# A change to a kernel

A Trainium2 kernel in Tile for eight cores. Each change is traced through the code before it is run; then its result is given, and at the end why.

## The inputs

From the reference program:

~~~python
D_MODEL = 2048
BATCH = 1
SEQ = 256
DEPTH = 1
HEAD_DIM = 128
LRU_BLOCKS = 6
LRU_BD = 128
LRU_W = LRU_BLOCKS * LRU_BD
LRU_C = 8.0
CONV_W = 4
SWA_HEADS = 6
SWA_W = SWA_HEADS * HEAD_DIM
DILATED_PATTERNS = ((128, 1), (512, 4), (2048, 16))
SB_HEADS = 4
SB_W = SB_HEADS * HEAD_DIM
MIX_W = LRU_W + SWA_W + SB_W
IN_W = 2 * LRU_W + 3 * SWA_W + 3 * SB_W
Q_BLOCK = 128
REL_BUCKETS = 32
REL_MAX_DIST = 2048
PEER_HEADS = 8
PEER_NKEYS = 128
PEER_EXPERTS = PEER_NKEYS * PEER_NKEYS
PEER_DQ = 256
PEER_TOPK = 16
TOK_BLOCK = 128
NEG_INF = -1e30
EPS = 1e-6
kernel_name = "hybrid_lru_dilated_stickbreak_peer_block"
_drawn_inputs = setup_float32
def setup_float32(seed: int = 0) -> dict:
    key = jax.random.key(0)
    ks = jax.random.split(key, 24)
    D = D_MODEL
    f32 = jnp.float32
    def nrm(k, shape, s):
        return jax.random.normal(k, shape, f32) * s
    u = jax.random.uniform(ks[13], (DEPTH, LRU_W), f32, minval=0.9, maxval=0.999)
    sig = u ** (1.0 / LRU_C)
    lam = jnp.log(sig) - jnp.log1p(-sig)
    return {
        "x": nrm(ks[0], (BATCH, SEQ, D), 1.0),
        "c": nrm(ks[1], (BATCH, D), 1.0),
        "w_mod": nrm(ks[2], (DEPTH, D, 6 * D), 0.5 * D ** -0.5),
        "b_mod": nrm(ks[3], (DEPTH, 6 * D), 0.02),
        "norm_mix": 1.0 + nrm(ks[4], (DEPTH, D), 0.02),
        "norm_ffn": 1.0 + nrm(ks[5], (DEPTH, D), 0.02),
        "w_in": nrm(ks[6], (DEPTH, D, IN_W), D ** -0.5),
        "conv_w": nrm(ks[7], (DEPTH, CONV_W, LRU_W), CONV_W ** -0.5),
        "conv_b": nrm(ks[8], (DEPTH, LRU_W), 0.02),
        "lru_w_rec": nrm(ks[9], (DEPTH, LRU_BLOCKS, LRU_BD, LRU_BD), LRU_BD ** -0.5),
        "lru_b_rec": nrm(ks[10], (DEPTH, LRU_W), 0.02),
        "lru_w_in": nrm(ks[11], (DEPTH, LRU_BLOCKS, LRU_BD, LRU_BD), LRU_BD ** -0.5),
        "lru_b_in": nrm(ks[12], (DEPTH, LRU_W), 0.02),
        "lru_lambda": lam,
        "rel_bias": nrm(ks[14], (REL_BUCKETS, SWA_HEADS), 0.1),
        "gnorm_lru": 1.0 + nrm(ks[15], (DEPTH, LRU_W), 0.02),
        "gnorm_swa": 1.0 + nrm(ks[16], (DEPTH, SWA_W), 0.02),
        "gnorm_sb": 1.0 + nrm(ks[17], (DEPTH, SB_W), 0.02),
        "w_out": nrm(ks[18], (DEPTH, MIX_W, D), MIX_W ** -0.5),
        "peer_wq": nrm(ks[19], (DEPTH, D, PEER_HEADS * PEER_DQ), D ** -0.5),
        "peer_subkeys": nrm(ks[20], (DEPTH, PEER_HEADS, 2, PEER_NKEYS, PEER_DQ // 2), (PEER_DQ // 2) ** -0.5),
        "peer_u": nrm(ks[21], (DEPTH, PEER_EXPERTS, D), D ** -0.5),
        "peer_v": nrm(ks[22], (DEPTH, PEER_EXPERTS, D), 1.0),
        "final_norm": 1.0 + nrm(ks[23], (D,), 0.02),
    }
def setup_float32(seed=0):
    import zlib
    import numpy as np
    out = dict(_drawn_inputs(seed))
    spreads = {}
    factors = {'norm_mix': 3.73,
     'conv_b': 2.819,
     'lru_b_rec': 31.574,
     'lru_b_in': 24.613,
     'rel_bias': 3.337,
     'gnorm_lru': 96.27,
     'gnorm_swa': 99.625,
     'gnorm_sb': 124.255,
     'final_norm': 23.201,
     'norm_ffn': 18.718}
    for name, (base, spread) in spreads.items():
        noise = np.random.default_rng([zlib.crc32(name.encode()), seed]).standard_normal(out[name].shape)
        drawn = base * np.exp(spread * noise) if base else spread * noise
        out[name] = jnp.asarray(drawn.astype(out[name].dtype))
    for name, factor in factors.items():
        out[name] = (out[name] * factor).astype(out[name].dtype)
    return out
def setup_inputs():
    return {k: jnp.asarray(v).astype(jnp.bfloat16) for k, v in setup_float32(0).items()}
~~~

## The kernel

This version passes the check below. Parts that the changes do not touch are left out, as marked.

~~~python
import numpy as np
import concourse.bass as bass
from concourse import mybir
from concourse.kernels.custom_comms.mesh import (
    tile_mesh_allgather_device,
    tile_mesh_alltoall_device,
    tile_mesh_reducescatter_device,
)
AF = mybir.ActivationFunctionType
ALU = mybir.AluOpType
BF = mybir.dt.bfloat16
F32 = mybir.dt.float32
U32 = mybir.dt.uint32
AX = mybir.AxisListType.X
GROUPS = [list(range(8))]
EPS = 1e-6
SCALE = 128.0 ** -0.5
def input_shard_spec():
    ax = ("core_a", "core_b", "hbm")
    return {
        "w_out": (None, None, ax),
        "peer_wq": (None, None, ax),
# ... lines 23 to 26 left out
def _bias_tables():
    dist = 255 - np.arange(512)
    d = np.maximum(dist, 0)
    large = 16 + (np.log(np.maximum(d, 1) / 16) / np.log(2048 / 16) * 16).astype(np.int32)
    large = np.minimum(large, 31)
    bucket = np.where(d < 16, d, large)
    mult = (d <= 128).astype(int) + ((d % 4 == 0) & (d <= 512)) + ((d % 16 == 0) & (d <= 2048))
# ... lines 34 to 48 stand in the diff
    c_ident = nc.inline_tensor(np.eye(128, dtype=np.float32), name="c_ident")
    c_flip = nc.inline_tensor(np.ascontiguousarray(np.eye(128, dtype=np.float32)[::-1]), name="c_flip")
    c_iota = nc.inline_tensor(np.tile(np.arange(128, dtype=np.float32), (128, 1)), name="c_iota")
    c_onehot = nc.inline_tensor(onehot_np, name="c_onehot")
# ... lines 53 to 56 left out
    with es:
        cst = es.enter_context(tc.sbuf_pool(name="cst", bufs=1))
        ps = es.enter_context(tc.psum_pool(name="ps", bufs=1))
        dr = es.enter_context(tc.tile_pool(name="dr", bufs=1, space=bass.MemoryType.DRAM))
        def bank(name="mm", bufs=5):
            return ps.tile([128, 512], F32, name="mm", tag="mm", bufs=bufs)
        def tbank():
            return ps.tile([128, 1024], BF, name="tp", tag="tp", bufs=3)
        ident = cst.tile([128, 128], F32, name="ident")
        identb = cst.tile([128, 128], BF, name="identb")
        iota = cst.tile([128, 128], F32, name="iota")
# ... lines 68 to 83 stand in the diff
            return b8p.tile(shape, dt, name=f"s{slot}", tag=f"s{slot}", bufs=1)
        def LL(slot, shape, dt=BF):
            return l8p.tile(shape, dt, name=f"l{slot}", tag=f"l{slot}", bufs=1)
        early_cm = tc.sbuf_pool(name="early", bufs=1)
        early = early_cm.__enter__()
        wz = early.tile([128, 512], BF, name="wz")
        V.memset(wz[:], 0.0)
        def rows(ap, n):
            return ap.rearrange("(r p) -> r p", p=128)
        D = nc.sync.dma_start
        D(out=par0[0:16, :], in_=rows(ins["c"][0], 16))
        D(out=par0[16:32, :], in_=rows(ins["norm_mix"][0], 16))
        D(out=ident[:], in_=c_ident[:, :])
        xt = LL(0, [128, 2, 2048])
# ... lines 98 to 124 stand in the diff
            d = nc.sync.dma_start(out=out, in_=in_, **kw)
            if after is not None:
                tc.add_manual_dep(
                    d.ins, after.ins.name,
                    mybir.DependencyInfo(mybir.DependencyClass.Sync, mybir.DependencyReason.DATA),
                    reason="yield to an exchange",
                )
            if len(flight) >= depth:
                tc.add_manual_dep(
                    d.ins, flight[-depth].ins.name,
                    mybir.DependencyInfo(mybir.DependencyClass.Sync, mybir.DependencyReason.DATA),
                    reason="pace",
                )
            flight.append(d)
            return d
        for tb in range(2):
            for q in range(4):
                bulk(xt[:, tb, q * 512:(q + 1) * 512], ins["x"][0, tb * 128:(tb + 1) * 128, q * 512:(q + 1) * 512])
        def load_mod(s, tl):
            w = tl([128, 16, 256])
            for kk in range(0, 16, 2):
                bulk(w[:, kk:kk + 2, :], wmod[:, kk:kk + 2, s, bass.ds(pid * 256, 256)])
            return w
# ... lines 148 to 166 stand in the diff
            bulk(wo[:, kk:kk + 2, :], wov[:, kk:kk + 2, :])
        wm2 = [load_mod(2, lambda sh: SL(12, sh))]
        uv = ins["peer_u"][0].rearrange("(e p) d -> p e d", p=128)
        vw = ins["peer_v"][0].rearrange("(e p) d -> p e d", p=128)
        uTs, uns, vvs = {}, {}, {}
        def load_pair(dst, slot, src, pr):
            dst[pr] = SL(slot, [128, 2, 2048])
# ... lines 174 to 187 stand in the diff
        pt0 = tbank()
        T.transpose(pt0[:, 0:32], par0[:], identb[0:32, 0:32])
        V.tensor_copy(pv[:, 0:32], pt0[:, 0:32])
        def col(i, n=1):
            return pv[:, i:i + n]
        csf = cst.tile([128, 16], F32, name="csf")
        cth = cst.tile([128, 16], F32, name="cth")
        cs2 = cst.tile([128, 16, 2], BF, name="cs2")
        S.activation(cth[:], col(0, 16), AF.Tanh, scale=0.5)
        V.scalar_tensor_tensor(csf[:], cth[:], 1.0, col(0, 16), ALU.add, ALU.mult)
# ... lines 198 to 210 left out
        def mod_piece(w, ns, base, dst, between=None):
            mp = bank()
            for s in range(ns):
                if between:
                    between(s)
                for j in range(2):
                    o = (s * 2 + j) * 2
                    for k in range(16):
                        T.matmul(mp[:, o:o + 2], w[s][:, k, j * 128:(j + 1) * 128], cs2[:, k, :],
                                 start=(k == 0), stop=(k == 15))
            t = cst.tile([128, ns * 2], F32, name=f"modt{base}")
            v = mp[:, 0:ns * 4].rearrange("p (a b) -> p a b", b=2)
            V.tensor_tensor(t[:], v[:, :, 0], pv[:, base:base + ns * 2], ALU.add)
            return V.tensor_tensor(dst, v[:, :, 1], t[:], ALU.add)
# ... lines 225 to 231 stand in the diff
            V.tensor_scalar(t[:], ss, 1.0 / nd, EPS, ALU.mult, ALU.add)
            P.tensor_tensor(r[:], t[:], mhalf[:, 0:width], ALU.pow)
            return r
        xss = cst.tile([128, 2], F32, name="xss")
        hhi = SL(4, [128, 16, 256])
        xsq2 = hhi[:].rearrange("p a b -> p (a b)")[:, 2048:4096]
        xsq = hhi[:].rearrange("p a b -> p (a b)")[:, 0:2048]
        S.activation(xsq, xt[:, 0, :], AF.Square, accum_out=xss[:, 0:1])
        V.scalar_tensor_tensor(xsq2, xt[:, 1, :], 1.0, xt[:, 1, :], ALU.mult, ALU.mult, accum_out=xss[:, 1:2])
        xr = cst.tile([128, 2], F32, name="xr")
        V.tensor_scalar(xr[:], xss[:], 1.0 / 2048, EPS, ALU.mult, ALU.add)
        S.activation(xr[:], xr[:], AF.Sqrt)
        V.reciprocal(xr[:], xr[:])
        dgf = early.tile([128, 2, 128], F32, name="dgf")
        dg = early.tile([128, 2, 2, 128], BF, name="dg")
        for tb in range(2):
# ... lines 248 to 262 stand in the diff
        G_(out=sk[:], in_=ins["peer_subkeys"][0, 0].rearrange("c k d -> k c d"))
        xnTs = [SL(2 + i, [128, 8, 256], F32) for i in range(2)]
        wb = bank()
        for _ in range(10):
            T.matmul(wb[:], wz[:, 0:128], wz[:], start=True, stop=True)
        mine = cst.tile([128, 4], F32, name="mine")
        def xn_some(s):
# ... lines 270 to 287 stand in the diff
        V.tensor_copy(Bcol[:], modall[:, :, 0:2])
        hlo = SL(5, [128, 16, 256])
        Af = Acol[:].rearrange("p a b -> p (a b)")
        Bf = Bcol[:].rearrange("p a b -> p (a b)")
        def xk(k):
            return xnTs[k // 8][:, k % 8, :]
        for k in range(16):
            if k % 3 == 2:
# ... lines 296 to 309 stand in the diff
            for k in range(16):
                T.matmul(o, w[:, k, :], src[:, k, :], start=(k == 0 and not lo), stop=(k == 15 and lo is not False))
        def zN(w, o):
            for tb in range(2):
                for k in range(16):
                    T.matmul(o[:, tb * 128:(tb + 1) * 128], hhi[:, k, tb * 128:(tb + 1) * 128], w[:, k, :],
                             start=(k == 0), stop=(k == 15))
        ysq = early.tile([128, 4, 128], BF, name="ysq")
# ... lines 318 to 324 stand in the diff
                T.transpose(tpb[:, s2 * 128:(s2 + 1) * 128], prob[:, s2 * 128:(s2 + 1) * 128], identb[:])
            pT = early.tile([128, 256], BF, name="pT", tag="pT", bufs=3)
            V.tensor_copy(pT[:, 0:blocks * 128], tpb[:, 0:blocks * 128])
            for s2 in range(blocks):
                T.matmul(dst_ps, vN[:, vsel, s2, :], pT[:, s2 * 128:(s2 + 1) * 128],
                         start=(s2 == 0), stop=(s2 == blocks - 1))
# ... lines 331 to 446 stand in the diff
        sp_ = bank()
        for i in range(4):
            T.matmul(sp_[:, i:i + 1], ysq[:, i, :], onesb[:], start=True, stop=True)
        V.tensor_copy(yabx[:, 256:260], sp_[:, 0:4])
        yabx_all = LL(3, [128, 8, 260], F32)
        yaball = yabx_all[:, :, 0:256].bitcast(BF).rearrange("p r (a f) -> p r a f", a=2)
        tile_mesh_allgather_device(tc, yabx_all[:], yabx[:], "R p f -> S p R f", replica_groups=GROUPS)
        def u_transpose(e, shared=True):
            if e % 2 == 0:
                uTs[e // 2] = SL((1, 2, 3, 4, 5, 0, 11, 8)[e // 2], [128, 2, 16, 128])
            un = uns[e // 2][:, e % 2, :]
            for half in range(2):
                tpb = tbank()
                for kk in range(8):
                    k = half * 8 + kk
                    T.transpose(tpb[:, kk * 128:(kk + 1) * 128], un[:, k * 128:(k + 1) * 128], identb[:])
                dst = uTs[e // 2][:, e % 2, half * 8:(half + 1) * 8, :].rearrange("p a b -> p (a b)")
                (V.tensor_copy if half == 0 and shared else S.copy)(dst, tpb[:])
            if e in (1, 3):
                load_pair(uns, 9 + e // 2, uv, 6 + e // 2)
        mine2 = cst.tile([128, 6], F32, name="mine2")
        mod_piece(wm2[:1], 1, 36, mine2[:, 0:2])
        def row_bcast(c2, name):
            b = bank()
            for j in range(2):
                d = cst.tile([128, 128], F32, name="dgt", tag="dgt", bufs=2)
                V.tensor_scalar(d[:], ident[:], c2[:, j:j + 1], None, ALU.mult)
                T.matmul(b[:, j * 128:(j + 1) * 128], ones[:], d[:], start=True, stop=True)
# ... lines 475 to 491 stand in the diff
        x1s = cst.tile([128, 2], F32, name="x1s")
        ob_c = bank()
# ... lines 494 to 505 stand in the diff
            S.activation(mxs[tb][:], obs[tb][:, 0:256], AF.Copy, scale=gr[:, tb:tb + 1])
        for tb in range(2):
            mx, ob = mxs[tb], obs[tb]
            V.scalar_tensor_tensor(mx[:], ob[:, 256:512], gr[:, 2 + tb:3 + tb], mx[:], ALU.mult, ALU.add)
# ... lines 510 to 526 stand in the diff
        h2 = late0.tile([128, 2, 256], BF, name="h2")
        h2T = late0.tile([128, 2, 256], BF, name="h2T")
        for tb in range(2):
# ... lines 530 to 537 stand in the diff
                T.transpose(tph[:, j * 256 + tb * 128:j * 256 + (tb + 1) * 128], h2[:, tb, j * 128:(j + 1) * 128], identb[:])
        V.tensor_copy(h2T[:].rearrange("p a b -> p (a b)"), tph[:, 0:512])
        h2all = LL(4, [128, 8, 2, 256])
        tile_mesh_allgather_device(tc, h2all[:], h2T[:], "R p a f -> S p R a f", replica_groups=GROUPS)
        early_cm.__exit__(None, None, None)
        for e in range(3, 6):
            u_transpose(e)
        h2k = h2all[:].rearrange("p r a f -> p (r a) f")
        actg = LL(0, [128, 16, 256])
# ... lines 547 to 567 left out
        u_transpose(6, shared=False)
        scp = bank()
        for tb in range(2):
# ... lines 571 to 597 left out
        for tb in range(2):
# ... lines 599 to 616 left out
        for tb in range(2):
# ... lines 618 to 628 left out
        for tb in range(2):
# ... lines 630 to 731 left out
~~~

## The check

Each version is built for the chip and then run in the instruction-level simulator with its race detector on. The run must end, and the outputs must be finite and agree with the reference within bounds. A version can fail by a data race, a semaphore race, a deadlock, NaN or inf, wrong values, a read of memory that it has not written, or a refusal by the build. The simulator fills memory that was never written with NaN and refuses most reads of bytes that still belong to an earlier tile. Tile gives a tile its slot at its first write; tiles of one tag take their slots in the order in which the code first writes them, while other ready work may be reordered; a deadlock over slots is found when the kernel is built.

## Change 1, to the kernel above

~~~diff
--- before.py
+++ after.py
@@ -34,15 +34,17 @@
     ok = (dist >= 0) & (mult > 0)
     onehot = np.zeros((32, 512), np.float32)
     onehot[bucket[ok], np.arange(512)[ok]] = 1.0
-    row = np.where(ok, np.log(np.maximum(mult, 1)), -1e30).astype(np.float32)[None, :]
+    row = np.where(ok, np.log(np.maximum(mult, 1)), -1e30).astype(np.float32)[None, :].repeat(2, 0)
     return onehot, row
 def kernel(tc, ins, outs):
     nc = tc.nc
     V, S, P, T = nc.vector, nc.scalar, nc.gpsimd, nc.tensor
     pid = nc.partition_id()
+    is3 = pid >= 3
     isB = pid >= 6
-    n6 = nc.s_assert_within(pid - isB * 2, 0, 5)
-    p2 = nc.s_assert_within((pid - 6) * isB, 0, 1)
+    p_l = nc.s_assert_within(pid - is3 * pid, 0, 2)
+    p_s = nc.s_assert_within((pid - 3) * (is3 - isB), 0, 2)
+    p_b = nc.s_assert_within((pid - 6) * isB, 0, 1)
     onehot_np, maskrow_np = _bias_tables()
     tq = np.arange(256)[:, None].reshape(2, 128, 1)
     sbmask_np = (np.arange(256)[None, None, :] >= tq).astype(np.float32)
@@ -68,16 +70,16 @@
         iotab = cst.tile([128, 128], BF, name="iotab")
         ones = cst.tile([128, 128], F32, name="ones")
         onesb = cst.tile([128, 1], BF, name="onesb")
-        mhalf = cst.tile([128, 8], F32, name="mhalf")
         zeros = cst.tile([128, 256], F32, name="zeros")
         par0 = cst.tile([32, 128], BF, name="par0")
-        par = cst.tile([32, 128], BF, name="par")
-        pv = cst.tile([128, 64], F32, name="pv")
+        par = cst.tile([48, 128], BF, name="par")
+        pv = cst.tile([128, 80], F32, name="pv")
         V.memset(par[:], 0.0)
         V.memset(ones[:], 1.0)
         V.memset(onesb[:], 1.0)
+        V.memset(zeros[:], 0.0)
+        mhalf = cst.tile([128, 8], F32, name="mhalf")
         V.memset(mhalf[:], -0.5)
-        V.memset(zeros[:], 0.0)
         l8p = es.enter_context(tc.sbuf_pool(name="l8p", bufs=1))
         b8p = es.enter_context(tc.sbuf_pool(name="b8p", bufs=1))
         def SL(slot, shape, dt=BF):
@@ -98,27 +100,27 @@
         wmod = ins["w_mod"][0].rearrange("(k p) (s c) -> p k s c", p=128, s=6)
         bmod = ins["b_mod"][0].rearrange("(s c) -> s c", s=6)
         G_ = P.dma_start
-        wrec = cst.tile([128, 128], BF, name="wrec")
-        wgin = cst.tile([128, 128], BF, name="wgin")
+        wrec = cst.tile([128, 2, 128], BF, name="wrec")
+        wgin = cst.tile([128, 2, 128], BF, name="wgin")
         sbm = early.tile([128, 2, 256], F32, name="sbm")
-        relb = cst.tile([32, 1], BF, name="relb")
+        relb = cst.tile([32, 2], BF, name="relb")
         ohb = early.tile([32, 512], BF, name="ohb")
-        mrow = early.tile([1, 512], F32, name="mrow")
+        mrow = early.tile([2, 512], F32, name="mrow")
         flip = cst.tile([128, 128], F32, name="flip")
         sk = cst.tile([128, 2, 128], BF, name="sk")
         xs = cst.tile([128, 2, 256], BF, name="xs")
         G_(out=ohb[:], in_=c_onehot[:, :])
         G_(out=mrow[:], in_=c_maskrow[:, :])
-        G_(out=relb[:], in_=ins["rel_bias"][:, bass.ds(n6, 1)])
+        G_(out=relb[:], in_=ins["rel_bias"][:, bass.ds(p_s * 2, 2)])
         G_(out=par[0:12, :], in_=bmod[:, bass.ds(pid * 256, 256)].rearrange("s (r p) -> s r p", p=128))
-        for i, nm in enumerate(("conv_b", "lru_b_rec", "lru_b_in", "lru_lambda", "gnorm_lru", "gnorm_swa")):
-            G_(out=par[16 + i:17 + i, :], in_=ins[nm][0:1, bass.ds(n6 * 128, 128)])
-        G_(out=par[23:27, :], in_=ins["conv_w"][0, :, bass.ds(n6 * 128, 128)])
-        G_(out=par[27:29, :], in_=ins["gnorm_sb"][0, bass.ds(p2 * 256, 256)].rearrange("(r p) -> r p", p=128))
+        for i, (nm, pr_) in enumerate((("conv_b", p_l), ("lru_b_rec", p_l), ("lru_b_in", p_l), ("lru_lambda", p_l),
+                                       ("gnorm_lru", p_l), ("gnorm_swa", p_s), ("gnorm_sb", p_b))):
+            G_(out=par[16 + 2 * i:18 + 2 * i, :], in_=rows(ins[nm][0, bass.ds(pr_ * 256, 256)], 2))
+        G_(out=par[30:38, :], in_=ins["conv_w"][0, :, bass.ds(p_l * 256, 256)].rearrange("w (r p) -> w r p", p=128))
         G_(out=par[12:14, :], in_=ins["norm_ffn"][0, bass.ds(pid * 256, 256)].rearrange("(r p) -> r p", p=128))
         G_(out=par[14:16, :], in_=ins["final_norm"][bass.ds(pid * 256, 256)].rearrange("(r p) -> r p", p=128))
-        G_(out=wrec[:], in_=ins["lru_w_rec"][0, bass.ds(n6, 1), :, :].rearrange("o j k -> (o j) k"))
-        G_(out=wgin[:], in_=ins["lru_w_in"][0, bass.ds(n6, 1), :, :].rearrange("o j k -> (o j) k"))
+        G_(out=wrec[:], in_=ins["lru_w_rec"][0, bass.ds(p_l * 2, 2), :, :].rearrange("o j k -> j o k"))
+        G_(out=wgin[:], in_=ins["lru_w_in"][0, bass.ds(p_l * 2, 2), :, :].rearrange("o j k -> j o k"))
         G_(out=flip[:], in_=c_flip[:, :])
         flight = []
         def bulk(out, in_, depth=6, after=None, **kw):
@@ -148,19 +150,12 @@
         wm1 = [load_mod(s, lambda sh, s=s: SL(s, sh)) for s in range(2)]
         win = ins["w_in"][0].rearrange("(k p) c -> p k c", p=128)
         wzs = [SL(6 + i, [128, 16, 2, 128]) for i in range(3)]
-        offA = [n6 * 128, n6 * 128 + 1536, n6 * 128 + 2304, n6 * 128 + 768, n6 * 128 + 3072]
-        offB = [p2 * 256 + 3840, p2 * 256 + 4352, p2 * 256 + 4864]
-        def load_b(i, after=None):
+        base_z = pid * 256
+        offz = [base_z + is3 * 768 + isB * 1536, base_z + is3 * 768 + isB * 1280 + 768, base_z + is3 * 768 + isB * 1024 + 1536]
+        for i in range(3):
+            oz = nc.s_assert_within(offz[i], 0, 5120)
             for kk in range(0, 16, 2):
-                bulk(wzs[i][:, kk:kk + 2, :, :], win[:, kk:kk + 2, bass.ds(offB[i], 256)].rearrange("p k (a c) -> p k a c", a=2),
-                     cond=isB, cond_hint=False)
-        def load_a(m, after=None):
-            for kk in range(0, 16, 2):
-                bulk(wzs[m // 2][:, kk:kk + 2, m % 2, :], win[:, kk:kk + 2, bass.ds(offA[m], 128)], cond=(pid < 6))
-        for i in range(3):
-            load_b(i)
-        for m in range(5):
-            load_a(m)
+                bulk(wzs[i][:, kk:kk + 2, :, :], win[:, kk:kk + 2, bass.ds(oz, 256)].rearrange("p k (a c) -> p k a c", a=2))
         wo = LL(1, [128, 16, 256])
         wov = ins["w_out"][0].rearrange("(k p) c -> p k c", p=128)
         for kk in range(0, 16, 2):
@@ -174,14 +169,9 @@
             for e2 in range(2):
                 for qq in range(4):
                     bulk(dst[pr][:, e2, qq * 512:(qq + 1) * 512], src[:, pr * 2 + e2, qq * 512:(qq + 1) * 512])
-        load_pair(uns, 9, uv, 0)
         wm2 += [load_mod(3, lambda sh: SL(0, sh)), load_mod(4, lambda sh: LL(4, sh))]
-        load_pair(uns, 10, uv, 1)
-        load_pair(uns, 11, uv, 2)
-        wq = LL(2, [128, 16, 256])
-        wqv = ins["peer_wq"][0].rearrange("(k p) c -> p k c", p=128)
-        for kk in range(0, 16, 2):
-            bulk(wq[:, kk:kk + 2, :], wqv[:, kk:kk + 2, :])
+        for pr in range(3):
+            load_pair(uns, 9 + pr, uv, pr)
         msched = tc.manual_schedule(engines={mybir.EngineType.PE, mybir.EngineType.DVE, mybir.EngineType.Activation})
         msched.__enter__()
         V.tensor_copy(identb[:], ident[:])
@@ -225,7 +215,7 @@
         def f32t(name, shape, pool=early):
             return pool.tile(shape, F32, name=name)
         bb = bank()
-        T.matmul(bb[0:1, :], relb[:], ohb[:], start=True, stop=True)
+        T.matmul(bb[0:2, :], relb[:], ohb[:], start=True, stop=True)
         def rstd_of(ss, width, nd, name):
             t = cst.tile([128, width], F32, name=name + "v")
             r = cst.tile([128, width], F32, name=name)
@@ -248,15 +238,15 @@
             V.tensor_scalar(dgf[:, tb, :], ident[:], xr[:, tb:tb + 1], None, ALU.mult)
             V.tensor_copy(dg[:, tb, 0, :], dgf[:, tb, :])
             V.tensor_tensor(dg[:, tb, 1, :], dgf[:, tb, :], dg[:, tb, 0, :], ALU.subtract)
-        V.tensor_tensor(mrow[:], bb[0:1, :], mrow[:], ALU.add)
-        bscr = dr.tile([1, 512], F32, name="bscr")
+        V.tensor_tensor(mrow[:], bb[0:2, :], mrow[:], ALU.add)
+        bscr = dr.tile([2, 512], F32, name="bscr")
         G_(out=bscr[:], in_=mrow[:])
-        M = f32t("M", [128, 2, 256])
-        Mr = f32t("Mr", [128, 2, 256])
-        for tb in range(2):
-            base = bscr[:]
-            src = bass.AP(tensor=base.tensor, offset=base.offset + 128 - tb * 128, ap=[[1, 128], [1, 256]])
-            G_(out=Mr[:, tb, :], in_=src)
+        Mr = f32t("Mr", [128, 2, 2, 256])
+        base = bscr[:]
+        for hd in range(2):
+            for tb in range(2):
+                src = bass.AP(tensor=base.tensor, offset=base.offset + hd * 512 + 128 - tb * 128, ap=[[1, 128], [1, 256]])
+                G_(out=Mr[:, hd, tb, :], in_=src)
         G_(out=iota[:], in_=c_iota[:, :])
         G_(out=sbm[:], in_=c_sbmask[:, :, :].rearrange("t p s -> p t s"))
         G_(out=xs[:], in_=ins["x"][0].rearrange("(t p) d -> p t d", p=128)[:, :, bass.ds(pid * 256, 256)])
@@ -270,18 +260,18 @@
             for k2 in ((0, 1, 2, 3, 4) if s == 0 else (5, 6, 7)):
                 xn_group(k2)
             if s == 0:
-                T.transpose(pt[:, 0:32], par[:], identb[0:32, 0:32])
-                V.tensor_copy(pv[:, 32:64], pt[:, 0:32])
+                T.transpose(pt[:, 0:48], par[:], identb[0:48, 0:48])
+                V.tensor_copy(pv[:, 32:80], pt[:, 0:48])
         pt = tbank()
         got_mod = mod_piece(wm1, 2, 32, mine[:], between=xn_some)
         modall = cst.tile([128, 8, 4], F32, name="modall")
         tile_mesh_allgather_device(tc, modall[:], mine[:], "R p f -> S p R f", replica_groups=GROUPS)
-        sp = cst.tile([128, 4], F32, name="sp")
-        S.activation(sp[:, 0:1], col(51), AF.Softplus, scale=-1.0)
-        V.tensor_scalar(sp[:, 1:2], sp[:, 0:1], -4.0, None, ALU.mult)
-        V.tensor_scalar(sp[:, 2:3], sp[:, 0:1], 4.0, None, ALU.mult)
-        hb = cst.tile([128, 2], F32, name="hb")
-        V.tensor_scalar(hb[:], pv[:, 49:51], 0.5, None, ALU.mult)
+        sp = cst.tile([128, 6], F32, name="sp")
+        S.activation(sp[:, 0:2], col(54, 2), AF.Softplus, scale=-1.0)
+        V.tensor_scalar(sp[:, 2:4], sp[:, 0:2], -4.0, None, ALU.mult)
+        V.tensor_scalar(sp[:, 4:6], sp[:, 0:2], 4.0, None, ALU.mult)
+        hb = cst.tile([128, 4], F32, name="hb")
+        V.tensor_scalar(hb[:], col(50, 4), 0.5, None, ALU.mult)
         Acol = cst.tile([128, 8, 2], F32, name="Acol")
         Bcol = cst.tile([128, 8, 2], F32, name="Bcol")
         V.scalar_tensor_tensor(Acol[:], modall[:, :, 2:4], 1.0, col(16, 16).rearrange("p (a b) -> p a b", b=2), ALU.add, ALU.mult)
@@ -296,14 +286,6 @@
                 S.activation(hhi[:, k, :], xk(k), AF.Identity, scale=Af[:, k:k + 1], bias=Bf[:, k:k + 1])
             else:
                 V.tensor_scalar(hhi[:, k, :], xk(k), Af[:, k:k + 1], Bf[:, k:k + 1], ALU.mult, ALU.add)
-        for k in range(16):
-            hf = early.tile([128, 256], F32, name="hf", tag="hf", bufs=5)
-            if k % 4 == 0:
-                V.scalar_tensor_tensor(hf[:], xk(k), Af[:, k:k + 1], hhi[:, k, :], ALU.mult, ALU.subtract)
-                V.tensor_scalar(hlo[:, k, :], hf[:], Bf[:, k:k + 1], None, ALU.add)
-            else:
-                S.activation(hf[:], xk(k), AF.Identity, scale=Af[:, k:k + 1], bias=Bf[:, k:k + 1])
-                (V if k % 4 == 1 else P).tensor_tensor(hlo[:, k, :], hf[:], hhi[:, k, :], ALU.subtract)
         V.tensor_copy(iotab[:], iota[:])
         def zT(w, o, lo=None):
             src = hlo if lo else hhi
@@ -318,7 +300,10 @@
         yabx = cst.tile([128, 260], F32, name="yabx")
         yab = yabx[:, 0:256].bitcast(BF).rearrange("p (a f) -> p a f", a=2)
         vN = early.tile([128, 2, 2, 128], BF, name="vN")
-        fA = [f32t(f"fA{i}", [128, 264]) for i in range(11)]
+        W0 = LL(0, [128, 8, 256], F32)
+        W2 = LL(2, [128, 8, 256], F32)
+        cps = [f32t(f"cp{i}", [128, 264]) for i in range(4)]
+        Pbs = [early.tile([128, 256], BF, name=f"Pb{i}") for i in range(4)]
         def pv_mm(prob, vsel, dst_ps, blocks):
             tpb = tbank()
             for s2 in range(blocks):
@@ -331,116 +316,152 @@
         def wt(m):
             return wzs[m // 2][:, :, m % 2, :]
         msched.__exit__(None, None, None)
-        msched = tc.manual_schedule(engines={mybir.EngineType.PE})
+        msched = tc.manual_schedule(engines={mybir.EngineType.PE, mybir.EngineType.DVE, mybir.EngineType.Activation})
         msched.__enter__()
-        with tc.If(pid < 6) as role:
-            z_l, z_b, z_v = bank(), bank(), bank()
-            zT(wt(0), z_l[:, 0:256])
-            zT(wt(1), z_b[:, 0:256], lo=False)
-            z_k = bank()
-            mb = bank()
-            T.matmul(mb[:], flip[:], Mr[:].rearrange("p a b -> p (a b)"), start=True, stop=True)
-            S.copy(M[:].rearrange("p a b -> p (a b)"), mb[:])
-            zT(wt(2), z_k[:, 0:256], lo=False)
-            xc, thr, thi, a_, tl, gx, u_, gg = (t[:, 0:256] for t in fA[0:8])
-            xa = z_l[:, 0:256]
-            V.tensor_scalar(xc, xa, col(58), col(48), ALU.mult, ALU.add)
-            for sft in range(1, 4):
-                V.scalar_tensor_tensor(xc[:, sft:], z_l[:, 0:256 - sft], col(58 - sft), xc[:, sft:], ALU.mult, ALU.add)
-            xcb = early.tile([128, 256], BF, name="xcb")
-            V.tensor_copy(xcb[:], xc)
-            qkT = f32t("qkT", [128, 512])
-            zT(wt(1), z_b[:, 0:256], lo=True)
-            S.copy(qkT[:, 0:256], z_b[:, 0:256])
-            gp = bank()
-            T.matmul(gp[:, 0:256], wrec[:], xcb[:], start=True, stop=True)
-            T.matmul(gp[:, 256:512], wgin[:], xcb[:], start=True, stop=True)
-            zT(wt(2), z_k[:, 0:256], lo=True)
-            V.tensor_copy(qkT[:, 256:512], z_k[:, 0:256])
-            lbs = []
-            for tb in range(2):
-                n = (tb + 1) * 128
-                lb = bank()
-                T.matmul(lb[:, 0:n], qkT[:, tb * 128:(tb + 1) * 128], qkT[:, 256:256 + n], start=True, stop=True)
-                lbs.append(lb)
-            zT(wt(3), z_l[:, 256:512])
-            zN(wt(4), z_v[:, 0:256])
-            S.activation(thr, gp[:, 0:256], AF.Tanh, scale=0.5, bias=hb[:, 0:1])
-            S.activation(tl, thr, AF.Tanh, scale=sp[:, 2:3], bias=sp[:, 2:3])
-            S.activation(thi, gp[:, 256:512], AF.Tanh, scale=0.5, bias=hb[:, 1:2])
-            S.activation(a_, thr, AF.Exp, scale=sp[:, 1:2], bias=sp[:, 1:2])
-            V.scalar_tensor_tensor(gx, thi, 1.0, xc, ALU.add, ALU.mult)
-            V.tensor_tensor(u_, a_, a_, ALU.mult)
-            V.scalar_tensor_tensor(u_, u_, 1.0, tl, ALU.add, ALU.mult)
-            ga = z_l[:, 256:512]
-            S.activation(gg, ga, AF.Square)
-            V.tensor_scalar(gg, gg, 0.044715, 1.0, ALU.mult, ALU.add)
-            V.tensor_tensor(gg, ga, gg, ALU.mult)
-            S.activation(gg, gg, AF.Tanh, scale=0.7978845608028654)
-            V.scalar_tensor_tensor(gg, gg, 1.0, ga, ALU.add, ALU.mult)
-            S.activation(u_, u_, AF.Sqrt)
-            V.scalar_tensor_tensor(u_, u_, 0.5, gx, ALU.mult, ALU.mult)
-            V.tensor_tensor_scan(xc, a_, u_, 0.0, ALU.mult, ALU.add)
-            V.scalar_tensor_tensor(gx, xc, 0.5, gg, ALU.mult, ALU.mult)
-            S.activation(ysq[:, 0:2, :].rearrange("p a b -> p (a b)"), gx, AF.Square)
-            V.tensor_scalar(yab[:, 0, :], gx, col(52), None, ALU.mult)
-            S.copy(vN[:, 0, :, :].rearrange("p b c -> p (b c)"), z_v[:, 0:256])
-            ybp = bank()
-            for tb in range(2):
-                n = (tb + 1) * 128
-                lb = lbs[tb]
-                L = fA[8 + tb]
-                st = f32t(f"st{tb}", [128, 4])
-                V.scalar_tensor_tensor(L[:, 0:n], lb[:, 0:n], SCALE, M[:, tb, 0:n], ALU.mult, ALU.add)
-                V.reduce_max(st[:, 0:1], L[:, 0:n], AX)
-                V.tensor_scalar(st[:, 1:2], st[:, 0:1], -1.0, None, ALU.mult)
-                S.activation(L[:, 0:n], L[:, 0:n], AF.Exp, bias=st[:, 1:2], accum_out=st[:, 2:3])
-                V.reciprocal(st[:, 3:4], st[:, 2:3])
-                Pn = early.tile([128, 256], BF, name=f"Pn{tb}")
-                V.tensor_scalar(Pn[:, 0:n], L[:, 0:n], st[:, 3:4], None, ALU.mult)
-                pv_mm(Pn, 0, ybp[:, tb * 128:(tb + 1) * 128], tb + 1)
-            S.activation(ysq[:, 2:4, :].rearrange("p a b -> p (a b)"), ybp[:, 0:256], AF.Square)
-            V.tensor_scalar(yab[:, 1, :], ybp[:, 0:256], col(53), None, ALU.mult)
+        with tc.If(pid < 3) as role:
+            z_x, z_g = bank(), bank()
+            wide = [w[:, 2 * i:2 * i + 2, :] for w in (W0, W2) for i in range(4)][:7]
+            xc, a_, tl, gx, u_, gg, thi = wide
+            flat = lambda t: t.rearrange("p a b -> p (a b)")
+            xcb = early.tile([128, 2, 256], BF, name="xcb")
+            gps = []
+            for b2 in range(2):
+                zT(wt(b2), z_x[:, b2 * 256:(b2 + 1) * 256])
+                xa = z_x[:, b2 * 256:(b2 + 1) * 256]
+                V.tensor_scalar(xc[:, b2, :], xa, col(68 + b2), col(48 + b2), ALU.mult, ALU.add)
+                for sft in range(1, 4):
+                    V.scalar_tensor_tensor(xc[:, b2, sft:], xa[:, 0:256 - sft], col(68 - 2 * sft + b2), xc[:, b2, sft:], ALU.mult, ALU.add)
+                V.tensor_copy(xcb[:, b2, :], xc[:, b2, :])
+            for b2 in range(2):
+                zT(wt(2 + b2), z_g[:, b2 * 256:(b2 + 1) * 256])
+            for b2 in range(2):
+                gp = bank()
+                T.matmul(gp[:, 0:256], wrec[:, b2, :], xcb[:, b2, :], start=True, stop=True)
+                T.matmul(gp[:, 256:512], wgin[:, b2, :], xcb[:, b2, :], start=True, stop=True)
+                S.activation(tl[:, b2, :], gp[:, 0:256], AF.Tanh, scale=0.5, bias=hb[:, b2:b2 + 1])
+                S.activation(thi[:, b2, :], gp[:, 256:512], AF.Tanh, scale=0.5, bias=hb[:, 2 + b2:3 + b2])
+                S.activation(a_[:, b2, :], tl[:, b2, :], AF.Exp, scale=sp[:, 2 + b2:3 + b2], bias=sp[:, 2 + b2:3 + b2])
+                S.activation(tl[:, b2, :], tl[:, b2, :], AF.Tanh, scale=sp[:, 4 + b2:5 + b2], bias=sp[:, 4 + b2:5 + b2])
+                V.scalar_tensor_tensor(gx[:, b2, :], thi[:, b2, :], 1.0, xc[:, b2, :], ALU.add, ALU.mult)
+                V.tensor_tensor(u_[:, b2, :], a_[:, b2, :], a_[:, b2, :], ALU.mult)
+                V.scalar_tensor_tensor(u_[:, b2, :], u_[:, b2, :], 1.0, tl[:, b2, :], ALU.add, ALU.mult)
+            S.activation(flat(gg), z_g[:], AF.Square)
+            V.tensor_scalar(flat(gg), flat(gg), 0.044715, 1.0, ALU.mult, ALU.add)
+            V.tensor_tensor(flat(gg), z_g[:], flat(gg), ALU.mult)
+            S.activation(flat(gg), flat(gg), AF.Tanh, scale=0.7978845608028654)
+            S.activation(flat(u_), flat(u_), AF.Sqrt)
+            V.scalar_tensor_tensor(flat(gg), flat(gg), 1.0, z_g[:], ALU.add, ALU.mult)
+            V.scalar_tensor_tensor(flat(u_), flat(u_), 0.5, flat(gx), ALU.mult, ALU.mult)
+            for b2 in range(2):
+                V.tensor_tensor_scan(xc[:, b2, :], a_[:, b2, :], u_[:, b2, :], 0.0, ALU.mult, ALU.add)
+                V.scalar_tensor_tensor(gx[:, b2, :], xc[:, b2, :], 0.5, gg[:, b2, :], ALU.mult, ALU.mult)
+                S.activation(ysq[:, 2 * b2:2 * b2 + 2, :].rearrange("p a b -> p (a b)"), gx[:, b2, :], AF.Square)
+                V.tensor_scalar(yab[:, b2, :], gx[:, b2, :], col(56 + b2), None, ALU.mult)
         with role.Else():
-            zq, zk, zv = bank(), bank(), bank()
-            qc = f32t("qkT", [128, 512])
-            kc = f32t("kc", [128, 512])
-            for i in range(2):
-                zT(wt(i), zq[:, i * 256:(i + 1) * 256])
-            S.copy(qc[:], zq[:])
-            Abs = {}
-            lofs = (0, 128)
-            def sb_scores(i):
-                lc = bank()
-                for tb in range(2):
-                    n = (tb + 1) * 128
-                    T.matmul(lc[:, lofs[tb]:lofs[tb] + n], qc[:, i * 256 + tb * 128:i * 256 + (tb + 1) * 128], kc[:, i * 256:i * 256 + n], start=True, stop=True)
-                for tb in range(2):
-                    n = (tb + 1) * 128
-                    om, cp = fA[2 * (2 * i + tb)], fA[2 * (2 * i + tb) + 1]
-                    S.activation(om[:, 0:n], lc[:, lofs[tb]:lofs[tb] + n], AF.Tanh, scale=0.5 * SCALE)
-                    V.tensor_scalar(om[:, 0:n], om[:, 0:n], -0.5, 0.5, ALU.mult, ALU.add)
-                    V.tensor_tensor(om[:, 0:n], om[:, 0:n], sbm[:, tb, 0:n], ALU.max)
-                    P.memset(cp[:, n:n + 1], 1.0)
-                    V.tensor_tensor_scan(cp[:, 0:n][:, ::-1], om[:, 0:n][:, ::-1], zeros[:, 0:n], 1.0, ALU.mult, ALU.add)
-                    Ab = early.tile([128, 256], BF, name=f"Ab{i}{tb}")
-                    V.tensor_tensor(Ab[:, 0:n], cp[:, 1:n + 1], cp[:, 0:n], ALU.subtract)
-                    Abs[i, tb] = Ab
-            zT(wt(2), zk[:, 0:256])
-            V.tensor_copy(kc[:, 0:256], zk[:, 0:256])
-            zT(wt(3), zk[:, 256:512])
-            V.tensor_copy(kc[:, 256:512], zk[:, 256:512])
-            sb_scores(0)
-            zN(wt(4), zv[:, 0:256])
-            sb_scores(1)
-            zN(wt(5), zv[:, 256:512])
-            S.copy(vN[:].rearrange("p a b c -> p (a b c)"), zv[:])
-            for i in range(2):
-                ycp = bank()
-                for tb in range(2):
-                    pv_mm(Abs[i, tb], i, ycp[:, tb * 128:(tb + 1) * 128], tb + 1)
-                S.activation(ysq[:, 2 * i:2 * i + 2, :].rearrange("p a b -> p (a b)"), ycp[:, 0:256], AF.Square)
-                V.tensor_scalar(yab[:, i, :], ycp[:, 0:256], col(59 + i), None, ALU.mult)
+            with tc.If(pid < 6) as role2:
+                for k in range(16):
+                    hf = early.tile([128, 256], F32, name="hf", tag="hf", bufs=5)
+                    if k % 4 == 0:
+                        V.scalar_tensor_tensor(hf[:], xk(k), Af[:, k:k + 1], hhi[:, k, :], ALU.mult, ALU.subtract)
+                        V.tensor_scalar(hlo[:, k, :], hf[:], Bf[:, k:k + 1], None, ALU.add)
+                    else:
+                        S.activation(hf[:], xk(k), AF.Identity, scale=Af[:, k:k + 1], bias=Bf[:, k:k + 1])
+                        (V if k % 4 == 1 else P).tensor_tensor(hlo[:, k, :], hf[:], hhi[:, k, :], ALU.subtract)
+                zq = [bank() for _ in range(2)]
+                zk = [bank() for _ in range(2)]
+                qT_, kT_ = W2[:, 0:2, :], W2[:, 2:4, :]
+                sts = [f32t(f"st{i}", [128, 4]) for i in range(4)]
+                Pns = Pbs
+                lofs = (0, 128)
+                lbs = {}
+                def swa_scores(hd):
+                    lb = tbank()[:].bitcast(F32)
+                    for tb in range(2):
+                        n = (tb + 1) * 128
+                        o = lb[:, lofs[tb]:lofs[tb] + n]
+                        T.matmul(o, flip[:], Mr[:, hd, tb, 0:n], start=True, stop=False)
+                        T.matmul(o, qT_[:, hd, tb * 128:(tb + 1) * 128], kT_[:, hd, 0:n], start=False, stop=True)
+                        lbs[hd, tb] = o
+                def swa_exp(hd):
+                    for tb in range(2):
+                        st = sts[2 * hd + tb]
+                        V.reduce_max(st[:, 0:1], lbs[hd, tb], AX)
+                        V.tensor_scalar(st[:, 1:2], st[:, 0:1], -1.0, None, ALU.mult)
+                        S.activation(W0[:, 2 * hd + tb, 0:(tb + 1) * 128], lbs[hd, tb], AF.Exp, bias=st[:, 1:2], accum_out=st[:, 2:3])
+                def swa_norm(hd):
+                    for tb in range(2):
+                        n = (tb + 1) * 128
+                        st = sts[2 * hd + tb]
+                        V.reciprocal(st[:, 3:4], st[:, 2:3])
+                        V.tensor_scalar(Pns[2 * hd + tb][:, 0:n], W0[:, 2 * hd + tb, 0:n], st[:, 3:4], None, ALU.mult)
+                for hd in range(2):
+                    zT(wt(hd), zq[hd][:, 0:256], lo=False)
+                for hd in range(2):
+                    zT(wt(2 + hd), zk[hd][:, 0:256], lo=False)
+                zT(wt(0), zq[0][:, 0:256], lo=True)
+                S.activation(qT_[:, 0, :], zq[0][:, 0:256], AF.Copy, scale=SCALE)
+                zT(wt(2), zk[0][:, 0:256], lo=True)
+                V.tensor_copy(kT_[:, 0, :], zk[0][:, 0:256])
+                zT(wt(1), zq[1][:, 0:256], lo=True)
+                S.activation(qT_[:, 1, :], zq[1][:, 0:256], AF.Copy, scale=SCALE)
+                swa_scores(0)
+                swa_exp(0)
+                zT(wt(3), zk[1][:, 0:256], lo=True)
+                V.tensor_copy(kT_[:, 1, :], zk[1][:, 0:256])
+                swa_norm(0)
+                zv = bank()
+                zN(wt(4), zv[:, 0:256])
+                swa_scores(1)
+                swa_exp(1)
+                zN(wt(5), zv[:, 256:512])
+                S.copy(vN[:].rearrange("p a b c -> p (a b c)"), zv[:])
+                swa_norm(1)
+                for hd in range(2):
+                    ybp = bank()
+                    for tb in range(2):
+                        pv_mm(Pns[2 * hd + tb], hd, ybp[:, tb * 128:(tb + 1) * 128], tb + 1)
+                    S.activation(ysq[:, 2 * hd:2 * hd + 2, :].rearrange("p a b -> p (a b)"), ybp[:, 0:256], AF.Square)
+                    V.tensor_scalar(yab[:, hd, :], ybp[:, 0:256], col(58 + hd), None, ALU.mult)
+            with role2.Else():
+                zq, zk, zv = bank(), bank(), bank()
+                qc = W0[:, 0:2, :].rearrange("p a b -> p (a b)")
+                kc = W0[:, 2:4, :].rearrange("p a b -> p (a b)")
+                for i in range(2):
+                    zT(wt(i), zq[:, i * 256:(i + 1) * 256])
+                S.copy(qc, zq[:])
+                Abs = {}
+                lofs = (0, 128)
+                def sb_scores(i):
+                    lc = bank()
+                    for tb in range(2):
+                        n = (tb + 1) * 128
+                        T.matmul(lc[:, lofs[tb]:lofs[tb] + n], qc[:, i * 256 + tb * 128:i * 256 + (tb + 1) * 128], kc[:, i * 256:i * 256 + n], start=True, stop=True)
+                    for tb in range(2):
+                        n = (tb + 1) * 128
+                        om, cp = W2[:, 2 * i + tb, :], cps[2 * i + tb]
+                        S.activation(om[:, 0:n], lc[:, lofs[tb]:lofs[tb] + n], AF.Tanh, scale=0.5 * SCALE)
+                        V.tensor_scalar(om[:, 0:n], om[:, 0:n], -0.5, 0.5, ALU.mult, ALU.add)
+                        V.tensor_tensor(om[:, 0:n], om[:, 0:n], sbm[:, tb, 0:n], ALU.max)
+                        P.memset(cp[:, n:n + 1], 1.0)
+                        V.tensor_tensor_scan(cp[:, 0:n][:, ::-1], om[:, 0:n][:, ::-1], zeros[:, 0:n], 1.0, ALU.mult, ALU.add)
+                        Ab = Pbs[2 * i + tb]
+                        V.tensor_tensor(Ab[:, 0:n], cp[:, 1:n + 1], cp[:, 0:n], ALU.subtract)
+                        Abs[i, tb] = Ab
+                zT(wt(2), zk[:, 0:256])
+                V.tensor_copy(kc[:, 0:256], zk[:, 0:256])
+                zT(wt(3), zk[:, 256:512])
+                V.tensor_copy(kc[:, 256:512], zk[:, 256:512])
+                sb_scores(0)
+                zN(wt(4), zv[:, 0:256])
+                sb_scores(1)
+                zN(wt(5), zv[:, 256:512])
+                S.copy(vN[:].rearrange("p a b c -> p (a b c)"), zv[:])
+                for i in range(2):
+                    ycp = bank()
+                    for tb in range(2):
+                        pv_mm(Abs[i, tb], i, ycp[:, tb * 128:(tb + 1) * 128], tb + 1)
+                    S.activation(ysq[:, 2 * i:2 * i + 2, :].rearrange("p a b -> p (a b)"), ycp[:, 0:256], AF.Square)
+                    V.tensor_scalar(yab[:, i, :], ycp[:, 0:256], col(60 + i), None, ALU.mult)
         msched.__exit__(None, None, None)
         msched = tc.manual_schedule(engines={mybir.EngineType.PE, mybir.EngineType.DVE, mybir.EngineType.Activation})
         msched.__enter__()
@@ -475,17 +496,24 @@
             r = cst.tile([128, 256], F32, name=name)
             S.copy(r[:], b[:, 0:256])
             return r
+        mod_piece(wm2[1:3], 2, 38, mine2[:, 2:6])
+        A2c = cst.tile([128, 2], F32, name="A2c")
+        V.scalar_tensor_tensor(A2c[:], mine2[:, 4:6], 1.0, col(44, 2), ALU.add, ALU.mult)
         g1b = row_bcast(mine2[:, 0:2], "g1b")
-        for e in range(2):
-            u_transpose(e)
-        yssall = cst.tile([128, 8, 4], F32, name="yssall")
+        B2b = row_bcast(mine2[:, 2:4], "B2b")
+        A2b = row_bcast(A2c[:], "A2b")
+        wq = LL(2, [128, 16, 256])
+        wqv = ins["peer_wq"][0].rearrange("(k p) c -> p k c", p=128)
+        for kk in range(0, 16, 2):
+            bulk(wq[:, kk:kk + 2, :], wqv[:, kk:kk + 2, :])
+        for pr in range(3, 6):
+            load_pair(uns, 11 - pr, uv, pr)
+        wm3 = [load_mod(5, lambda sh: SL(12, sh))]
         late0 = cst
-        V.tensor_copy(yssall[:], yabx_all[:, :, 256:260])
+        yss_in = yabx_all[:, :, 256:260]
         gs = cst.tile([128, 3, 2], F32, name="gs")
-        for tb in range(2):
-            V.reduce_sum(gs[:, 0, tb:tb + 1], yssall[:, 0:6, tb], AX)
-            V.reduce_sum(gs[:, 1, tb:tb + 1], yssall[:, 0:6, 2 + tb], AX)
-            V.reduce_sum(gs[:, 2, tb:tb + 1], yssall[:, 6:8, :].rearrange("p r (a t) -> p t r a", t=2)[:, tb], mybir.AxisListType.XY)
+        for g, (lo_, hi_) in enumerate(((0, 3), (3, 6), (6, 8))):
+            V.reduce_sum(gs[:, g, :], yss_in[:, lo_:hi_, :].rearrange("p r (a t) -> p t r a", t=2), mybir.AxisListType.XY)
         V.tensor_scalar(gs[:, 2, :], gs[:, 2, :], 768.0 / 512.0, None, ALU.mult)
         gr = rstd_of(gs[:].rearrange("p a b -> p (a b)"), 6, 768, "gr")
         x1 = cst.tile([128, 2, 256], F32, name="x1")
@@ -494,12 +522,9 @@
         obs = []
         for tb in range(2):
             ob = bank()
-            for r in range(6):
-                T.matmul(ob[:, 0:256], yaball[:, r, 0, tb * 128:(tb + 1) * 128], wo[:, r, :], start=(r == 0), stop=(r == 5))
-            for r in range(6):
-                T.matmul(ob[:, 256:512], yaball[:, r, 1, tb * 128:(tb + 1) * 128], wo[:, 6 + r, :], start=(r == 0), stop=(r == 5))
-            for h in range(4):
-                T.matmul(ob_c[:, tb * 256:(tb + 1) * 256], yaball[:, 6 + h // 2, h % 2, tb * 128:(tb + 1) * 128], wo[:, 12 + h, :], start=(h == 0), stop=(h == 3))
+            for j in range(16):
+                o = (ob[:, 0:256], ob[:, 256:512], ob_c[:, tb * 256:(tb + 1) * 256])[j // 6]
+                T.matmul(o, yaball[:, j // 2, j % 2, tb * 128:(tb + 1) * 128], wo[:, j, :], start=(j % 6 == 0), stop=(j % 6 == 5 or j == 15))
             obs.append(ob)
         mxs = [late0.tile([128, 256], F32, name=f"mx{tb}") for tb in range(2)]
         for tb in range(2):
@@ -510,17 +535,11 @@
             V.scalar_tensor_tensor(mx[:], ob_c[:, tb * 256:(tb + 1) * 256], gr[:, 4 + tb:5 + tb], mx[:], ALU.mult, ALU.add)
             V.tensor_tensor(mx[:], mx[:], g1b[:], ALU.mult)
             V.tensor_tensor(x1[:, tb, :], mx[:], xs[:, tb, :], ALU.add)
-            S.activation(mx[:], x1[:, tb, :], AF.Square, accum_out=x1s[:, tb:tb + 1])
+            V.scalar_tensor_tensor(mx[:], x1[:, tb, :], 1.0, x1[:, tb, :], ALU.mult, ALU.mult, accum_out=x1s[:, tb:tb + 1])
+        for e in range(3):
+            u_transpose(e, shared=False)
         x1sall = cst.tile([128, 8, 2], F32, name="x1sall")
         tile_mesh_allgather_device(tc, x1sall[:], x1s[:], "R p f -> S p R f", replica_groups=GROUPS)
-        mod_piece(wm2[1:3], 2, 38, mine2[:, 2:6])
-        for pr in range(3, 6):
-            load_pair(uns, 11 - pr, uv, pr)
-        wm3 = [load_mod(5, lambda sh: SL(12, sh))]
-        A2c = cst.tile([128, 2], F32, name="A2c")
-        V.scalar_tensor_tensor(A2c[:], mine2[:, 4:6], 1.0, col(44, 2), ALU.add, ALU.mult)
-        B2b = row_bcast(mine2[:, 2:4], "B2b")
-        A2b = row_bcast(A2c[:], "A2b")
         x1t = cst.tile([128, 2], F32, name="x1t")
         V.reduce_sum(x1t[:], x1sall[:].rearrange("p r f -> p f r"), AX)
         x1r = rstd_of(x1t[:], 2, 2048, "x1r")
@@ -530,8 +549,6 @@
             t = late0.tile([128, 256], F32, name="h2t", tag="h2t", bufs=2)
             V.scalar_tensor_tensor(t[:], x1[:, tb, :], x1r[:, tb:tb + 1], A2b[:], ALU.mult, ALU.mult)
             V.tensor_tensor(h2[:, tb, :], t[:], B2b[:], ALU.add)
-        for e in range(2, 3):
-            u_transpose(e, shared=False)
         tph = tbank()
         for j in range(2):
             for tb in range(2):
~~~

### Trace

**Step 1. The hunks in order.**
- Mask row doubled to [2,512]. The core split becomes `pid<3` LRU, 3–5 SWA, 6–7 stick-breaking, with registers `p_l`, `p_s`, `p_b`.
- `par` grows to 48 rows and `pv` to 80 columns; the memsets of `zeros` and `mhalf` swap.
- Parameter loads carry two blocks or heads per core.
- `wzs` is loaded unconditionally from `offz`.
- `wq`, `uns` and `wm2` loads are reordered.
- The bias goes through two rows, and `Mr` becomes [128,2,2,256].
- The `par` transpose is 48 wide; `sp` and `hb` widen.
- The `hlo` loop moves into the SWA branch.
- `W0`/`W2` on tags l0/l2 replace `fA`.
- The If becomes nested with three roles, and PE, DVE and ACT follow code order inside it.
- After the gather, `mod_piece`, the broadcasts, the loads, the group sums, the output projection and the `u_transpose` calls change or move.

**Step 2. Role registers and columns.** `p_l = pid - is3*pid` gives 0,1,2,0,0,0,0,0. `p_s = (pid-3)*(is3-isB)` gives 0,0,0,0,1,2,0,0. `p_b` gives 1 only at pid 7. All lie inside their asserts.

For `offz`:
- pid 0 reads 0, 768, 1536. The third is unused by LRU.
- pid 3 reads 768+768=1536, 768+768+768=2304, 768+768+1536=3072. These are the old q, k and v bases.
- pid 6 reads 1536+768+1536=3840, then 4352, then 4864, equal to the old `offB`.
- pid 7 ends at 5120, and 5120+256=5376, the value of IN_W.

Bounds and contents agree.

**Step 3. Does each `col()` index follow the new rows?** Column = 32 + row. With `16+2*i`: conv_b 48–49, b_rec 50–51, b_in 52–53, lambda 54–55, gnorm_lru 56–57, gnorm_swa 58–59, gnorm_sb 60–61.

`par[30:38]` holds conv_w as w*2+r, so tap 3 is column 68+b2. `col(68 - 2*sft + b2)` gives 66, 64, 62 for shifts 1–3. norm_ffn stays at 44.

`col(50, 4)` yields `hb` columns 0–1 for rec and 2–3 for in, read as `b2` and `2+b2`. `sp[:,2+b2]` is the -4 form and `sp[:,4+b2]` the +4 form, the roles of the old columns 1 and 2.

`V.memset(par[:], 0.0)` covers rows 38–47, so the transpose reads no unwritten byte. `identb[0:48, 0:48]` matches K=48, and 48 output columns are even, as the Trainium skill's PSUM page wants for 2-byte transposes.

**Step 4. Bias path.** `relb` [32,2] against `ohb` [32,512] gives `bb[0:2]`. `mrow` has two partitions and `bscr` 1024 floats. The largest source index is hd*512+128+127+255 = hd*512+510, inside the row.

After the flip, row t reads index 255-tb*128-t+s, so dist = tb*128+t-s, correct for both tb. DRAM write and reads go through one tile, which Tile orders.

**Step 5. LRU branch on W0/W2.** The seven views are xc, a_, tl, gx in W0 and u_, gg, thi in W2, disjoint 2×256 slices. `tl` first holds the rec tanh; `a_` reads it, then `tl` is overwritten in place. That order is fixed, since both are ACT instructions and Tile adds the dependency.

gx reads xc before the scan replaces it. z_x's two halves are complete groups in sequence: the second `start` clears bits only, and the first half is finished. DVE reading half 0 while PE writes half 1 would collide, but Tile serializes same-bank accesses of two engines. No instruction has two PSUM inputs; `gg` and `z_g` are one SBUF and one PSUM.

**Step 6. Are there open accumulation groups sharing a bank in SWA?** `zT(..., lo=False)` omits stop, and four groups stay open. `zq` and `zk` are two separate `bank()` each, so four banks, and no `start` clears another.

`lb` is a `tbank` viewed as 512 floats. tb=0 uses 0:128 and tb=1 uses 128:384. For each tb the flip matmul starts and the qk matmul adds and stops before the next `start`. The view is F32, so no accumulation happens in bf16.

The bias is unscaled and q carries SCALE, matching the old `SCALE*lb + M`. Masked entries stay near -1e30, finite, and each row has its diagonal valid.

**Step 7. Can the forced order cycle?** mm has 5 buffers: zq×2, zk×2, then zv. The first `ybp` needs zq[0], freed by the ACT copy to `qT_`.
- DVE order: kT0, max of head 0, kT1, norm 0, max of head 1, norm 1.
- PE order: scores 0, zk[1] lo, zv, scores 1, zv's second half, then pv.
- ACT order: q copies, exp 0, exp 1, `vN` copy.

DVE's max 0 needs PE scores 0, which needs kT0, already earlier. Head 1's max needs scores 1, which needs kT1, earlier on DVE. Norm 1 follows exp 1. tp takes 3 buffers: two score banks freed by exp, then the pv transposes.

`hf` has five buffers. hf5 reuses hf0, whose reader `V.tensor_scalar` at k=0 comes earlier. No cycle forms.

**Step 8. Unwritten reads by role.** `hlo` is written only in SWA and read only there (`lo=True`). `vN` is written in SWA and SB and not read in LRU. `cps` lives only in SB, with column n set by `P.memset`. `Pbs` are read over 0:n or 0:blocks*128, as written.

`yab` and all four `ysq` rows are filled in each role before the gather. LRU writes ysq 2*b2..2*b2+1 and yab b2.

**Step 9. Slot order and paced loads.** l0: xt, W0, actg. l2: W2, wq, and later grc. Each is 8192 bytes, and the old readers precede the new writers.

The `bulk` chain runs wm2, uns 0–2, then wq (after the branches), uns 3–5 in slots 8, 7, 6 (after `wzs`), wm3 in slot 12 (after `mod_piece(wm2[:1])`), then uns 6 in slot 9 (after transposes 0 and 1). PE needs wm2 and uns 0–1 before those points, and both are loaded earlier in the chain. No load waits on a later PE instruction that itself waits on the load.

The early pool shrinks: eleven fA of 1056 bytes, M, qkT, kc, two Pn and four Ab tiles go, while four cps, four Pbs, 2 KiB of Mr, a second half of xcb and st2 and st3 come. Space is no question.

**Step 10. Tail.** yaball index j//2, j%2 gives LRU blocks at j 0–5, SWA heads at 6–11, SB at 12–15, matching `wo[:, j, :]`. Starts fall at 0, 6, 12 and stops at 5, 11, 15. Group sums take ranks 0–3, 3–6, 6–8 over (r,a), leaving t, so `gs[:, g, :]` is [128,2].

`mine2[:,2:6]` is written before `A2c` and the broadcasts. The x1 square on DVE has both inputs from the same start partition. `u_transpose(0..2)` all land before the loop from 3.

**Step 11. Weighing.** No fault was met. The nested If is the least documented construct: the described If/Else form says nothing on nesting, and the collective helpers' queues are unseen. The riskiest new access is the score pair accumulated in a bitcast `tbank`; it is closed by `start=True, stop=False` followed at once by `start=False, stop=True` for each tb. The forecast is a pass.

Verdict before the run: it passes the check (chance of passing: 82 in 100).

### Result

The version passed the check.

## Why change 1 passed

A near version deadlocked:

~~~text
concourse.bass_interp.DeadlockException: Deadlock detected!
Tile l2_601 (needed by I-613, BassTileConditionalBlock from kernel.py::325) is waiting for a slot of tag 'l2' (without tag= or offset=, a tile's tag is its name) of pool 'l8p' (bufs=1); all of that tag's slots are held by l2_343.
Tile s8_1386 (needed by I-1387, InstDMACopy from kernel.py::127) is waiting for a slot of tag 's8' (without tag= or offset=, a tile's tag is its name) of pool 'b8p' (bufs=1); all of that tag's slots are held by s8_255.
If the tiles on a line above must be live at the same time, raise bufs= for their tag or give some of them another tag.
[cut]
~~~

From that version to this one:

~~~diff
--- before.py
+++ after.py
@@ -173,8 +173,4 @@
         for pr in range(3):
             load_pair(uns, 9 + pr, uv, pr)
-        wq = LL(2, [128, 16, 256])
-        wqv = ins["peer_wq"][0].rearrange("(k p) c -> p k c", p=128)
-        for kk in range(0, 16, 2):
-            bulk(wq[:, kk:kk + 2, :], wqv[:, kk:kk + 2, :])
         msched = tc.manual_schedule(engines={mybir.EngineType.PE, mybir.EngineType.DVE, mybir.EngineType.Activation})
         msched.__enter__()
@@ -507,4 +503,8 @@
         B2b = row_bcast(mine2[:, 2:4], "B2b")
         A2b = row_bcast(A2c[:], "A2b")
+        wq = LL(2, [128, 16, 256])
+        wqv = ins["peer_wq"][0].rearrange("(k p) c -> p k c", p=128)
+        for kk in range(0, 16, 2):
+            bulk(wq[:, kk:kk + 2, :], wqv[:, kk:kk + 2, :])
         for pr in range(3, 6):
             load_pair(uns, 11 - pr, uv, pr)
~~~

The easiest place to break is tag `l2` of pool `l8p`, `bufs=1`, shared by `W2 = LL(2, [128, 8, 256], F32)` and `wq = LL(2, [128, 16, 256])`. The deciding rule is the check's statement that a tile takes its slot at its first write, in code order within a tag.

Here `W2` is first written inside the role branches, and the `wq` loads stand after them, past `A2b = row_bcast(A2c[:], "A2b")`. `W2` therefore takes the slot first, none of its readers waits on `wq`, and the `wq` loads wait until those readers are done.

The near version put those `bulk(wq[:, kk:kk + 2, :], ...)` loads before the branches. `wq` took `l2` first, evidently `l2_343`, and `l2_601`, needed by the `BassTileConditionalBlock` I-613, waited for it. The reads of `wq` are in left-out lines, so their place is inferred: they form the queries from `h2all`, which depends on the branch outputs through the gathers, so the slot could not be released before the branches ran.

The second line of the message follows from the first: `s8_255` is likely `wzs[2]`, read inside the blocked conditional, and `s8_1386` likely `uns[3]`, loaded into slot 8.

In the kernel before the change, the early `wq` load was safe because no `W2` existed on `l2`. The build found the deadlock, so no program reached a chip.

The trace in hindsight. The forecast was right. Step 9 decided it: it lists "l2: W2, wq" and places the `wq` loads "after the branches", the order the near version reversed. It does not say what the reverse order would do, and step 11 ranked the bitcast score pair as riskiest instead. Recounted and agreeing: the `offz` values up to 5120+256=5376, the conv columns 68, 66, 64, 62, the largest bias index 510, and 1056 bytes per `fA` tile. The pass settles step 11's doubt about the nested If for the builder and simulator; on a chip it is not run. Step 9's view of `wq` and `actg` rests partly on left-out readers.

To carry over. When a change gives a new scratch tile a tag with `bufs=1` that a prefetched weight already uses, compare the code order of their first writes with the last reads of whichever comes first. A weight loaded early holds the slot until reads that may depend on the scratch tile.
